# A change to a kernel

A Trainium2 kernel in raw Bass. Each change is traced through the code before it is run; then its result is given, and at the end why.

## The inputs

From the reference program:

~~~python
D_MODEL = 1024
BATCH = 1
SEQ = 256
DEPTH = 2
N_A_LAYERS = DEPTH // 2
N_B_LAYERS = DEPTH - N_A_LAYERS
EPS = 1e-6
D_FF = 2816
FFN_RES = 0.5
HGRN_HEADS = 8
HGRN_EXPAND = 128
HGRN_F_DIM = HGRN_HEADS * HGRN_EXPAND
HGRN_V_HEAD = D_MODEL // HGRN_HEADS
HGRN_CHUNK = 64
HGRN_IN_DIM = 2 * HGRN_F_DIM + 2 * D_MODEL
DIFF_HEADS = 8
DIFF_HEAD_DIM = D_MODEL // (2 * DIFF_HEADS)
DIFF_V_DIM = 2 * DIFF_HEAD_DIM
DIFF_Q_DIM = 2 * DIFF_HEADS * DIFF_HEAD_DIM
DIFF_KV_DIM = 2 * DIFF_HEADS * DIFF_HEAD_DIM + DIFF_HEADS * DIFF_V_DIM
Q_BLOCK = 128
N_BUCKETS = 32
MAX_DISTANCE = 128
kernel_name = "yoco_hgrn2_diffattn_macaron"
_drawn_inputs = setup_inputs
def setup_inputs(seed: int = 0) -> dict:
    key = jax.random.key(seed)
    ks = jax.random.split(key, 16)
    f32 = jnp.float32
    def nrm(k, shape, fan_in):
        return jax.random.normal(k, shape, f32) * fan_in ** -0.5
    def gain(k, shape):
        return 1.0 + 0.02 * jax.random.normal(k, shape, f32)
    return {
        "x": jax.random.normal(ks[0], (BATCH, SEQ, D_MODEL), f32),
        "norm_w": gain(ks[1], (DEPTH, 3, D_MODEL)),
        "ffn_w_in": nrm(ks[2], (DEPTH, 2, D_MODEL, 2 * D_FF), D_MODEL),
        "ffn_w_out": nrm(ks[3], (DEPTH, 2, D_FF, D_MODEL), D_FF),
        "hgrn_w_in": nrm(ks[4], (N_A_LAYERS, D_MODEL, HGRN_IN_DIM), D_MODEL),
        "hgrn_lower_bounds": 0.1 * jax.random.normal(ks[5], (DEPTH, HGRN_F_DIM), f32),
        "hgrn_gnorm_w": gain(ks[6], (N_A_LAYERS, HGRN_V_HEAD)),
        "hgrn_w_out": nrm(ks[7], (N_A_LAYERS, D_MODEL, D_MODEL), D_MODEL),
        "kv_norm_w": gain(ks[8], (D_MODEL,)),
        "w_kv": nrm(ks[9], (D_MODEL, DIFF_KV_DIM), D_MODEL),
        "rel_bias": 0.5 * jax.random.normal(ks[10], (N_BUCKETS, DIFF_HEADS), f32),
        "diff_w_q": nrm(ks[11], (N_B_LAYERS, D_MODEL, DIFF_Q_DIM), D_MODEL),
        "diff_lambda": 0.1 * jax.random.normal(ks[12], (N_B_LAYERS, 4, DIFF_HEAD_DIM), f32),
        "diff_subln_w": gain(ks[13], (N_B_LAYERS, DIFF_V_DIM)),
        "diff_w_out": nrm(ks[14], (N_B_LAYERS, D_MODEL, D_MODEL), D_MODEL),
        "final_norm_w": gain(ks[15], (D_MODEL,)),
    }
def setup_inputs(seed=0):
    import zlib
    import numpy as np
    out = dict(_drawn_inputs(seed))
    spreads = {}
    factors = {'hgrn_lower_bounds': 6.85,
     'hgrn_gnorm_w': 4.164,
     'kv_norm_w': 4.4,
     'diff_subln_w': 5.939,
     'final_norm_w': 2.862}
    for name, (base, spread) in spreads.items():
        noise = np.random.default_rng([zlib.crc32(name.encode()), seed]).standard_normal(out[name].shape)
        drawn = base * np.exp(spread * noise) if base else spread * noise
        out[name] = __import__('jax').numpy.asarray(drawn.astype(out[name].dtype))
    for name, factor in factors.items():
        out[name] = (out[name] * factor).astype(out[name].dtype)
    return out
~~~

## The kernel

This version passes the check below. Parts that the changes do not touch are left out, as marked.

~~~python
import math
import concourse.bass as bass
import numpy as np
from concourse import mybir
from concourse.alu_op_type import AluOpType as ALU
F32 = mybir.dt.float32
F32R = mybir.dt.float32r
U32 = mybir.dt.uint32
ACT = mybir.ActivationFunctionType
AX_X = mybir.AxisListType.X
ds = bass.ds
P = 128
EPS = 1e-6
MASKED = -3.0e38
CHUNK = 64
N_BUCKETS = 32
MAX_DISTANCE = 128
RING = 4
LOTS = 8
def shape_constants(T):
    ident = np.eye(P, dtype=np.float32)
    m, c = np.arange(P)[:, None], np.arange(P)[None, :]
# ... lines 23 to 29 left out
    bucket = np.where(rel < exact, rel, np.minimum(large, N_BUCKETS - 1))
    onehot = (np.arange(N_BUCKETS)[:, None] == bucket[None, :]).astype(np.float32)
    return {"c_ident": ident, "c_causal": causal, "c_resets": np.ascontiguousarray(resets),
            "c_onehot": onehot}
def trunk(nc, x, norm_w, ffn_w_in, ffn_w_out, hgrn_w_in, hgrn_lower_bounds, hgrn_gnorm_w,
          hgrn_w_out, kv_norm_w, w_kv, rel_bias, diff_w_q, diff_lambda, diff_subln_w,
          diff_w_out, final_norm_w, c_ident, c_causal, c_resets, c_onehot, out):
    _, T, D = x.shape
    F = ffn_w_out.shape[2]
    H = rel_bias.shape[1]
    KD, KF, TB = D // P, F // P, T // P
    NP_IN = F // 256
    NP_OUT = D // 256
    HP = H // 2
    DH = diff_lambda.shape[2]
    LAMBDA_INIT = 0.8 - 0.6 * math.exp(-0.3 * 1)
    assert T == 256 and D == 1024 and KF == 22 and H == 8 and DH == 64
    WHOLE = [(0, 4), (4, 4)]
    QUARTERS = [(0, [(0, 3), (3, 3)]), (6, [(0, 3), (3, 2)]),
                (11, [(0, 3), (3, 3)]), (17, [(0, 3), (3, 2)])]
    FFN_SLABS = 2 * NP_IN + 4 * NP_OUT
    S_FFN1 = 0
    S_HGRN = S_FFN1 + FFN_SLABS
    S_HOUT = S_HGRN + 4 * HP
    S_FFN2 = S_HOUT + NP_OUT
    S_KV = S_FFN2 + FFN_SLABS
    S_FFN3 = S_KV + 8
    S_DIFF = S_FFN3 + FFN_SLABS
    S_DOUT = S_DIFF + 4
    S_FFN4 = S_DOUT + NP_OUT
    S_END = S_FFN4 + FFN_SLABS
    FFNS = [(S_FFN1, 0), (S_FFN2, 1), (S_FFN3, 2), (S_FFN4, 3)]
    W_NORM = {0: 0, 1: KD, 2: 2 * KD, 3: 3 * KD, 4: 4 * KD, 5: 5 * KD, 6: 7 * KD}
    W_KV = 6 * KD
    W_LB = 8 * KD
    W_GN = 10 * KD
    W_SUB = W_GN + 1
    NCOL = W_SUB + 1
    VECTORS = [(norm_w.rearrange("l s (c p) -> (l s c) p", p=P), 0),
# ... lines 69 to 72 left out
    at = [16512]
    def place(name, shape, dt, offset=None):
        size = 4 * int(np.prod(shape[1:]))
        where = at[0] if offset is None else offset
        if offset is None:
            at[0] += -(-size // 32) * 32
        return nc.alloc_sbuf_tensor_at(name, list(shape), dt, offset=where), where
# ... lines 80 to 109 left out
    AX_, AY_ = at_hhi + 4 * KD * T, at_hlo + 4 * KD * T
    B2 = 4 * 512
    def scratch(name, shape, offset):
        return place(name, shape, F32, offset)[0]
# ... lines 114 to 126 left out
    state = scratch("state", [P, 2, 3, P], at_w + 512 + 5 * B2)
    fr, fg, kk, lg, bc, dm, dl, e0 = (
        scratch(n, [P, 2, T], at_z + j * B2) for j, n in enumerate(("fr", "fg", "kk", "lg", "bc", "dm", "dl", "e0")))
    e1, e2, e3, qr, sg, qq = (
        scratch(n, [P, 2, T], AX_ + j * B2) for j, n in enumerate(("e1", "e2", "e3", "qr", "sg", "qq")))
    qi, ki, kd, qe = (scratch(n, [P, 2, T], AY_ + j * B2) for j, n in enumerate(("qi", "ki", "kd", "qe")))
    o_sb = scratch("o_sb", [P, TB, 2, P], AY_ + 4 * B2)
    o_sq = scratch("o_sq", [P, TB, 2, P], AY_ + 5 * B2)
    bias = scratch("bias", [P, H, T], at_z)
    q_T = scratch("q_T", [P, 2 * HP, T], at_z + 8192)
    NS = P + T
    sc = scratch("sc", [P, 2, 2, NS], AX_)
    pr = scratch("pr", [P, 2, NS], AX_ + 4 * 4 * NS)
    pa = scratch("pa", [P, NS], AX_ + 6 * 4 * NS)
    p_T = scratch("p_T", [P, 2, NS], AY_)
    y_rows = scratch("y_rows", [P, TB, D], at_z)
    y_w = scratch("y_w", [P, KD, T], at_w)
    banks = [nc.alloc_psum_tensor(f"bank{b}", [P, 512], F32) for b in range(8)]
    bias_dram = nc.dram_tensor("bias_scratch", [H, T + P], F32, kind="Internal")
    bias_wide = nc.dram_tensor("bias_wide", [P, H * (T + P)], F32, kind="Internal")
    def sem(name):
        return nc.alloc_semaphore(name)
    lot_landed = [sem(f"lot_landed{j}") for j in range(LOTS)]
    hi_split, lo_split, slab_used = sem("hi_split"), sem("lo_split"), sem("slab_used")
    x_landed = [sem(f"x_landed{j}") for j in range(2)]
    vec_landed = [sem("vec_landed_sp"), sem("vec_landed_act")]
    ident_landed, hg_landed = sem("ident_landed"), sem("hg_landed")
    tab_landed, lam_landed = sem("tab_landed"), sem("lam_landed")
    ones_set, neg_set, aT_zeroed, brow_set = sem("ones_set"), sem("neg_set"), sem("aT_zeroed"), sem("brow_set")
    x_turned, vec_turned, cols_ready = sem("x_turned"), sem("vec_turned"), sem("cols_ready")
    brow_done, brow_ready, bias_stored, bias_widened, bias_landed = (
        sem("brow_done"), sem("brow_ready"), sem("bias_stored"), sem("bias_widened"), sem("bias_landed"))
    lb_step, lb_exp, lam_dot, lam_exp, lam_step = (
        sem("lb_step"), sem("lb_exp"), sem("lam_dot"), sem("lam_exp"), sem("lam_step"))
    resid_act = sem("resid_act")
    even_done, half_ready, resid_ready = sem("even_done"), sem("half_ready"), sem("resid_ready")
    xh_ready, xl_ready, kxh_ready, kxl_ready = (
        sem("xh_ready"), sem("xl_ready"), sem("kxh_ready"), sem("kxl_ready"))
    sumsq_step, stat_done, ms_ready, rstd_ready, diag_ready, rb_done, rb_ready = (
        sem("sumsq_step"), sem("stat_done"), sem("ms_ready"), sem("rstd_ready"), sem("diag_ready"),
        sem("rb_done"), sem("rb_ready"))
    gate_scaled, silu_ready, hid_ready, hidh_ready, hidl_ready = (
        sem("gate_scaled"), sem("silu_ready"), sem("hid_ready"), sem("hidh_ready"), sem("hidl_ready"))
    fr_ready, fsig_ready, f_ready, lg_ready, bc_ready, d_ready, k_ready = (
        sem("fr_ready"), sem("fsig_ready"), sem("f_ready"), sem("lg_ready"), sem("bc_ready"), sem("d_ready"), sem("k_ready"))
    qr_ready, qsig_ready, q_ready = sem("qr_ready"), sem("qsig_ready"), sem("q_ready")
    e_ready, ki_ready, kqd_ready = sem("e_ready"), sem("ki_ready"), sem("kqd_ready")
    coreA_done, kdr_ready, aT_ready, coreB_done, st_ready = (
        sem("coreA_done"), sem("kdr_ready"), sem("aT_ready"), sem("coreB_done"), sem("st_ready"))
    hv_ready, gsig_ready, hgate_ready = sem("hv_ready"), sem("gsig_ready"), sem("hgate_ready")
    o_done, o_ready, osq_ready, oss_ready, oms_ready, ors_ready, on_step = (
        sem("o_done"), sem("o_ready"), sem("osq_ready"), sem("oss_ready"), sem("oms_ready"), sem("ors_ready"), sem("on_step"))
    oT_done, oh_ready, ol_ready = sem("oT_done"), sem("oh_ready"), sem("ol_ready")
    kv_ready, qT_ready = sem("kv_ready"), sem("qT_ready")
    sc_done, sc_ready, nmx_ready, exp_ready, rcp_ready, rl_ready, pa_ready, pr_ready, pT_done, pT_ready = (
        sem("sc_done"), sem("sc_ready"), sem("nmx_ready"), sem("exp_ready"), sem("rcp_ready"), sem("rl_ready"),
        sem("pa_ready"), sem("pr_ready"), sem("pT_done"), sem("pT_ready"))
    yw_ready, y_turned, y_ready, y_stored = sem("yw_ready"), sem("y_turned"), sem("y_ready"), sem("y_stored")
    def fh(pair):
        return 2 * (pair % 2), 2 * (pair % 2) + 1
    def u_of(head, c):
        j = (c // 2) * 2 + head
        return banks[6 + c % 2][:, j * P:(j + 1) * P]
    def out_bank(m, c):
        return ((0, 1, 2, 3, 5, 6, 4, 7), (0, 1, 2, 3, 4, 6, 5, 7))[m][c]
    def turn_bank(m):
        return banks[(7, 5)[m]]
    block = nc.Block()
    block.__enter__()
    @block.sync
    def _(sp):
        def lot(s, i, b, src):
            m = 2 * s + b
            kc = src.shape[1]
            if m >= LOTS:
                sp.wait_ge(lo_split, m - LOTS + 1 + 8 * i)
            sp.dma_start(raw[:, m % LOTS, 0:kc, :], src).then_inc(lot_landed[m % LOTS], 16)
        def slab(s, i, w, k_first, lots, col):
            for b, (k0, kc) in enumerate(lots):
                lot(s, i, b, w[:, k_first + k0:k_first + k0 + kc, ds(col, 256)])
        def ffn(base, l, j):
            win = ffn_w_in[l, j].rearrange("(k p) n -> p k n", p=P)
            wout = ffn_w_out[l, j].rearrange("(k p) n -> p k n", p=P)
            def pair(s, i, col):
                slab(s, i, win, 0, WHOLE, col)
                slab(s + 1, i, win, 0, WHOLE, col + F)
            start = 0
            if base == 0:
                pair(0, 0, 0)
                slab(2, 0, win, 0, WHOLE, 256)
                sp.dma_start(table[:], rel_bias).then_inc(tab_landed, 16)
                sp.dma_start(onehot[:], c_onehot).then_inc(tab_landed, 16)
                sp.dma_start(lam_rows[:], diff_lambda[0].partition_broadcast(P)).then_inc(lam_landed, 16)
                sp.dma_start(causal[:], c_causal).then_inc(hg_landed, 16)
                sp.dma_start(resets[:], c_resets).then_inc(hg_landed, 16)
                slab(3, 0, win, 0, WHOLE, 256 + F)
                start = 2
            loops = (NP_IN - start) // 2
            with sp.Fori(0, loops) as i:
                pair(base + 2 * start, i, i * 512 + start * 256)
                pair(base + 2 * start + 2, i, i * 512 + (start + 1) * 256)
            if start + 2 * loops < NP_IN:
                pair(base + 2 * NP_IN - 2, 0, (NP_IN - 1) * 256)
            with sp.Fori(0, NP_OUT) as i:
                for q, (k_first, lots) in enumerate(QUARTERS):
                    slab(base + 2 * NP_IN + q, i, wout, k_first, lots, i * 256)
# ... lines 233 to 244 left out
        for dp in range(NP_OUT):
            slab(S_HOUT + dp, 0, who, 0, WHOLE, dp * 256)
        ffn(S_FFN2, 0, 1)
        wkv = w_kv.rearrange("(k p) n -> p k n", p=P)
# ... lines 249 to 266 left out
    def _(pe):
        mm = nc.tensor.matmul
        def three(o, whi, wlo, xhi, xlo, first, last):
            mm(o, whi, xhi, start=first, stop=False)
            mm(o, whi, xlo, start=False, stop=False)
            return mm(o, wlo, xhi, start=False, stop=last)
        def split_wait(s, i, b):
            pe.wait_ge(lo_split, 2 * s + b + 1 + 8 * i)
        def features(s, i, lots, outs, ahi, alo, k_first=0, first=True, last=True, act=None, middle=None):
            for g in range(2):
                for b, (k0, kc) in enumerate(lots):
                    if g == 0:
                        split_wait(s, i, b)
                    for k in range(k0, k0 + kc):
                        if act is not None and g == 0:
                            pe.wait_ge(act[0], act[1](k_first + k))
                        final = last and k == lots[-1][0] + lots[-1][1] - 1
                        wc = slice(g * P, (g + 1) * P)
                        ins = three(outs[g], w_hi[:, s % RING, k, wc], w_lo[:, s % RING, k, wc],
                                    ahi[:, k_first + k, :], alo[:, k_first + k, :],
                                    first and k == 0, final)
                if g == 0 and middle is not None:
                    ins.then_inc(middle, 1)
            ins.then_inc(slab_used, 1)
# ... lines 291 to 302 left out
        def two(bank):
            return [bank[:, 0:T], bank[:, T:2 * T]]
        def stat(r):
            pe.wait_ge(sumsq_step, 15 * r)
            for tb in range(TB):
                ins = mm(banks[4][:, tb:tb + 1], sumsq[:, tb * P:(tb + 1) * P], ones[:, 0:1],
                         start=True, stop=True)
            ins.then_inc(stat_done, 1)
        def spread(r):
            pe.wait_ge(diag_ready, r + 1)
            mm(banks[5][:, 0:T], ones[:], diag[:], start=True, stop=True).then_inc(rb_done, 1)
        def x_chunk(r):
            return (xl_ready, lambda k: 8 * r + k + 1)
        def ffn(base, f, r_in, r_out, stats):
            def pair(s, i, p, act=None, mid=()):
                g_bank, u_bank = fh(p)
                if p >= 2 or not isinstance(i, int):
                    pe.wait_ge(gate_scaled, NP_IN * f + p - 1 + 2 * i)
                features(s, i, WHOLE, two(banks[g_bank]), x_hi, x_lo, act=act)
                if mid and r_in:
                    stat(r_in)
                elif mid:
                    pe.wait_ge(tab_landed, 32)
                    mm(banks[3][0:H, 0:T], table[:], onehot[:], start=True, stop=True).then_inc(brow_done, 1)
                if p >= 2 or not isinstance(i, int):
                    pe.wait_ge(hid_ready, NP_IN * f + p - 1 + 2 * i)
                features(s + 1, i, WHOLE, two(banks[u_bank]), x_hi, x_lo)
                if mid:
                    spread(r_in)
            pair(base, 0, 0, act=x_chunk(r_in), mid=stats)
            if r_in == 0:
                pe.wait_ge(brow_ready, 1)
            pair(base + 2, 0, 1)
            with pe.Fori(0, 4) as i:
                pair(base + 4, i, 2)
                pair(base + 6, i, 3)
            pair(base + 20, 0, 10)
            sb = base + 2 * NP_IN
            def out_pair(s, i, c, wait):
                if wait:
                    pe.wait_ge(resid_ready, 8 * r_out + c + 1 - 4 + 1 + 2 * i)
                b = [banks[4 + c % 4][:, 0:T], banks[4 + (c + 1) % 4][:, 0:T]]
                for q, (k_first, lots) in enumerate(QUARTERS):
                    pe.wait_ge(hidl_ready, NP_IN * f + (NP_IN if q == 3 else NP_IN - 1))
                    features(s + q, i, lots, b, h_hi, h_lo, k_first=k_first, first=q == 0,
                             last=q == 3, middle=even_done if q == 3 else None)
            out_pair(sb, 0, 0, False)
            out_pair(sb + 4, 0, 2, False)
            out_pair(sb + 8, 0, 4, True)
            out_pair(sb + 12, 0, 6, True)
        def out_part(base, m, dp, g, k0, k1):
            o = banks[out_bank(m, 2 * dp + g)][:, 0:T]
            for k in range(k0, k1):
                if g == 0 and k % 4 == 0:
                    split_wait(base + dp, 0, k // 4)
                if g == 0:
                    pe.wait_ge(ol_ready, HP * m + k // 2 + 1)
                wc = slice(g * P, (g + 1) * P)
                ring = (base + dp) % RING
                ins = three(o, w_hi[:, ring, k, wc], w_lo[:, ring, k, wc], h_hi[:, k, :], h_lo[:, k, :],
                            k == 0, k == KD - 1)
            if k1 == KD:
                ins.then_inc(slab_used if g else even_done, 1)
        def mixer_out(base, m):
            for dp in range(NP_OUT):
                for g in range(2):
                    out_part(base, m, dp, g, KD - 2 if dp < NP_OUT - 1 else 0, KD)
        def turn_out(m, p):
            pe.wait_ge(on_step, (2 * (p + 1) if m == 0 else 2 * HP + p + 1))
            for head in range(2):
                for tb in range(TB):
                    ins = nc.tensor.transpose(turn_bank(m)[:, head * T + tb * P:head * T + (tb + 1) * P],
                                              o_sb[:, tb, head, :], ident[:])
            ins.then_inc(oT_done, 1)
        pe.wait_ge(ident_landed, 16)
        for c in range(KD):
            if c == 2:
                for q in range(2):
                    pe.wait_ge(vec_landed[q], 16 * 3)
                nc.tensor.transpose(banks[0][:, 0:NCOL], vec_rows[0:NCOL, :], ident[0:NCOL, 0:NCOL]).then_inc(vec_turned, 1)
            if c % 4 == 0:
                pe.wait_ge(x_landed[c // 4], 16)
            for tb in range(TB):
                ins = nc.tensor.transpose(banks[4 + c // 2][:, (c % 2) * T + tb * P:(c % 2) * T + (tb + 1) * P],
                                          x_rows[:, tb, c * P:(c + 1) * P], ident[:])
            if c % 2:
                ins.then_inc(x_turned, 1)
        pe.wait_ge(ones_set, 1)
        pe.wait_ge(cols_ready, 1)
        ffn(S_FFN1, 0, 0, 1, True)
        def core_a(i, after=True):
            pe.wait_ge(kqd_ready, i + 1)
            pe.wait_ge(ki_ready, i + 1)
            if after:
                pe.wait_ge(o_ready, i)
            for tb in range(TB):
                for head in range(2):
                    nc.tensor.transpose(banks[4][:, (2 * tb + head) * P:(2 * tb + head + 1) * P],
                                        kd[:, head, tb * P:(tb + 1) * P], ident[:])
            for head in range(2):
                for tb in range(TB):
                    t = slice(tb * P, (tb + 1) * P)
                    ins = mm(banks[5][:, (2 * head + tb) * P:(2 * head + tb + 1) * P], ki[:, head, t],
                             qi[:, head, t], start=True, stop=True)
            ins.then_inc(coreA_done, 1)
        def core_b(i):
            pe.wait_ge(kdr_ready, i + 1)
            pe.wait_ge(hv_ready, i + 1)
            for head in range(2):
                for c in range(3):
                    tok = slice(CHUNK * (c % 2), CHUNK * (c % 2) + CHUNK)
                    ins = mm(u_of(head, c), kd_rows[tok, c // 2, head, :],
                             hv[tok, c // 2, head * P:(head + 1) * P], start=True, stop=True)
            ins.then_inc(coreB_done, 1)
        def core_c(i):
            pe.wait_ge(aT_ready, i + 1)
            pe.wait_ge(st_ready, 6 * (i + 1))
            for tb in range(TB):
                for head in range(2):
                    lo = (2 * tb + head) * P
                    ins = mm(banks[4][:, lo:lo + P], a_T[:, head, tb, :], hv[:, tb, head * P:(head + 1) * P],
                             start=True, stop=tb == 0)
                    for c in (2 * tb, 2 * tb + 1):
                        if c:
                            rows = slice(CHUNK * (c % 2), CHUNK * (c % 2) + CHUNK)
                            ins = mm(banks[4][rows, lo:lo + P], qe[:, head, c * CHUNK:(c + 1) * CHUNK],
                                     state[:, head, c - 1, :], start=False, stop=True, skip_group_check=tb == 0)
            ins.then_inc(o_done, 1)
        features(S_HGRN, 0, WHOLE, two(banks[0]), x_hi, x_lo, act=x_chunk(1))
        stat(1)
        features(S_HGRN + 1, 0, WHOLE, two(banks[1]), x_hi, x_lo)
        spread(1)
        tokens(S_HGRN + 2, 0, banks[2], x_hi, x_lo)
        tokens(S_HGRN + 3, 0, banks[3], x_hi, x_lo)
        pe.wait_ge(fr_ready, 1)
        features(S_HGRN + 4, 0, WHOLE, two(banks[0]), x_hi, x_lo)
        core_a(0, after=False)
        def head_pair(s, i, n, last):
            pe.wait_ge(qr_ready, i + n)
            features(s + 1, i, WHOLE, two(banks[1]), x_hi, x_lo)
            core_b(i + n - 1)
            tokens(s + 2, i, banks[2], x_hi, x_lo)
            core_c(i + n - 1)
            pe.wait_ge(hgate_ready, i + n)
            tokens(s + 3, i, banks[3], x_hi, x_lo)
            if not last:
                pe.wait_ge(fr_ready, i + n + 1)
                features(s + 4, i, WHOLE, two(banks[0]), x_hi, x_lo)
                turn_out(0, i + n - 1)
                core_a(i + n)
        with pe.Fori(0, HP - 2) as i:
            head_pair(S_HGRN + 4, i, 1, False)
        last = HP - 1
        head_pair(S_HGRN + 4 * last, 0, last, True)
        turn_out(0, last - 1)
        pe.wait_ge(qr_ready, HP)
        out_part(S_HOUT, 0, 0, 0, 0, KD - 2)
        core_a(last)
        out_part(S_HOUT, 0, 0, 1, 0, KD - 2)
        core_b(last)
        pe.wait_ge(hgate_ready, HP)
        out_part(S_HOUT, 0, 1, 0, 0, KD - 2)
        core_c(last)
        out_part(S_HOUT, 0, 1, 1, 0, KD - 2)
        for g in range(2):
            out_part(S_HOUT, 0, 2, g, 0, KD - 2)
        turn_out(0, last)
        mixer_out(S_HOUT, 0)
        ffn(S_FFN2, 1, 2, 3, True)
        for j in range(8):
            if j >= 4:
                pe.wait_ge(kv_ready, j - 3)
            if j < 4:
                features(S_KV + j, 0, WHOLE, two(banks[j % 4]), kx_hi, kx_lo,
                         act=(kxl_ready, lambda k: k + 1) if j == 0 else None)
            else:
                tokens(S_KV + j, 0, banks[j % 4], kx_hi, kx_lo)
            if j == 0:
                stat(3)
            if j == 1:
                spread(3)
        pe.wait_ge(kv_ready, 8)
        ffn(S_FFN3, 2, 3, 4, False)
        def scores(h):
            pe.wait_ge(qT_ready, 2 if h < 4 else 4)
            if h >= 2:
                pe.wait_ge(sc_ready, 4 * (h - 1))
            rows = slice(DH * (h % 2), DH * (h % 2) + DH)
            for m in range(2):
                bank = banks[2 * (h % 2) + m]
                n = m * HP + h // 2
                mm(bank[:, 0:P], q_T[rows, n, 0:P], k_T[rows, n, 0:P], start=True, stop=True)
                ins = mm(bank[:, P:NS], q_T[rows, n, P:T], k_T[rows, n, 0:T], start=True, stop=True)
            ins.then_inc(sc_done, 1)
        def turn_probs(h):
            pe.wait_ge(pr_ready, 2 * (h + 1))
            for j in range(3):
                ins = nc.tensor.transpose(banks[4][:, j * P:(j + 1) * P], pr[:, h % 2, j * P:(j + 1) * P], ident[:])
            ins.then_inc(pT_done, 1)
        def values(h):
# ... lines 503 to 511 left out
            if h % 2:
                ins.then_inc(o_done, 1)
        for j in range(4):
            features(S_DIFF + j, 0, WHOLE, two(banks[j]), x_hi, x_lo,
                     act=x_chunk(4) if j == 0 else None)
            if j == 0:
                stat(4)
# ... lines 519 to 532 left out
        for dp in range(NP_OUT - 1):
            for g in range(2):
                out_part(S_DOUT, 1, dp, g, 0, KD - 2)
        mixer_out(S_DOUT, 1)
        ffn(S_FFN4, 3, 5, 6, True)
# ... lines 538 to 545 left out
    def _(act):
        A = nc.scalar.activation
        def split(s, i, lots):
            for b, (k0, kc) in enumerate(lots):
                split_lot(2 * s + b, i, k0, kc)
        def split_lot(m, i, k0, kc):
            s = m // 2
            act.wait_ge(lot_landed[m % LOTS], 16 * (m // LOTS + 1) + 16 * i)
            if m % 2 == 0 and s >= RING:
                act.wait_ge(slab_used, s - RING + 1 + 4 * i)
            A(w_hi[:, s % RING, k0:k0 + kc, :], raw[:, m % LOTS, 0:kc, :], ACT.Copy).then_inc(hi_split, 1)
# ... lines 557 to 564 left out
        def ffn(base, f, r_out):
            def pair(s, i, p, lots_g=WHOLE, lots_u=WHOLE):
                split(s + 4, i, lots_g)
                act.wait_ge(gate_scaled, NP_IN * f + p + 1 + 2 * i)
                A(gate_s[:, p % 2, :], gate_s[:, p % 2, :], ACT.Silu).then_inc(silu_ready, 1)
                split(s + 5, i, lots_u)
                act.wait_ge(hid_ready, NP_IN * f + p + 1 + 2 * i)
                A(h_hi[:, ds(2 * p + 4 * i, 2), :], gate_s[:, p % 2, :].rearrange("p (c t) -> p c t", c=2),
                  ACT.Copy).then_inc(hidh_ready, 1)
            pair(base, 0, 0)
            with act.Fori(0, 4) as i:
                pair(base + 2, i, 1)
                pair(base + 4, i, 2)
            pair(base + 18, 0, 9, QUARTERS[0][1], QUARTERS[1][1])
            pair(base + 20, 0, 10, QUARTERS[2][1], QUARTERS[3][1])
            sb = base + 2 * NP_IN
            def out_pair(s, i, dp, lots4):
                for q in range(3):
                    if lots4[q]:
                        split(s + 4 + q, i, lots4[q])
                for g in range(2):
                    if r_out < 6:
                        x_high(r_out, 2 * dp + g, i, 2)
                if lots4[3]:
                    split(s + 7, i, lots4[3])
            with act.Fori(0, NP_OUT - 1) as i:
                out_pair(sb, i, 0, [q[1] for q in QUARTERS])
            nxt = sb + 4 * NP_OUT
            out_pair(nxt - 4, 0, NP_OUT - 1, [WHOLE if nxt + q < S_END else None for q in range(4)])
        def mixer_out(base, r_out):
            for c in range(KD):
                x_high(r_out, c)
                if c == KD - 3:
                    split(base + RING, 0, WHOLE)
            for q in range(1, RING):
                split(base + RING + q, 0, WHOLE)
        def o_square(n):
            act.wait_ge(o_ready, n)
            A(o_sq[:], o_sb[:], ACT.Square).then_inc(osq_ready, 1)
        def o_high(m, n, p, w):
            act.wait_ge(oT_done, n)
            A(h_hi[:, ds(2 * p, 2), :], turn_bank(m)[:].rearrange("p (c t) -> p c t", c=2), ACT.Copy,
              scale=w).then_inc(oh_ready, 1)
        def x_first(c):
            A(x_hi[:, c, :], resid[:, c, :], ACT.Copy,
              scale=cols[:, c + W_NORM[0]:c + W_NORM[0] + 1]).then_inc(xh_ready, 1)
# ... lines 611 to 629 left out
        act.wait_ge(resid_ready, 8)
        x_first(4)
        x_first(5)
        split_lot(1, 0, 4, 4)
        resid_chunks(3)
        split(1, 0, WHOLE)
        for tb in range(TB):
            ins = A(x_rows[:, tb, :], x_rows[:, tb, :], ACT.Square, accum_out=m_sq[:, tb:tb + 1])
        ins.then_inc(stat_done, 1)
        for s in range(2, 4):
            split(s, 0, WHOLE)
        act.wait_ge(lb_step, 2)
        A(lb_tmp[:, 2:4, :], lb_tmp[:, 0:2, :], ACT.Exp).then_inc(lb_exp, 1)
        act.wait_ge(lam_dot, 1)
        A(lam4[:, 2:4], lam4[:, 0:2], ACT.Exp).then_inc(lam_exp, 1)
        act.wait_ge(brow_ready, 1)
        act.wait_ge(brow_set, 1)
        act.dma_start(bias_dram[:, :], bias_rows[:]).then_inc(bias_stored, 16)
        ffn(S_FFN1, 0, 1)
        act.wait_ge(bias_stored, 16)
        act.dma_start(bias_wide[:, :], bias_dram.ap().rearrange("h r -> (h r)").partition_broadcast(P)
                      ).then_inc(bias_widened, 16)
        def head_pair(s, i, prev, first):
            n = i + (0 if first else prev + 1)
            split(s + 4, i, WHOLE)
            act.wait_ge(fr_ready, n + 1)
            A(fg[:], fr[:], ACT.Sigmoid).then_inc(fsig_ready, 1)
            split(s + 5, i, WHOLE)
            act.wait_ge(qr_ready, n + 1)
            A(sg[:], qr[:], ACT.Sigmoid).then_inc(qsig_ready, 1)
            act.wait_ge(f_ready, n + 1)
            A(lg[:], fg[:], ACT.Ln).then_inc(lg_ready, 1)
            act.wait_ge(d_ready, n + 1)
            A(e2[:], dm[:], ACT.Exp, scale=-1.0).then_inc(e_ready, 1)
            A(e3[:], dl[:], ACT.Exp).then_inc(e_ready, 1)
            A(e1[:], dm[:], ACT.Exp).then_inc(e_ready, 1)
            A(e0[:], bc[:], ACT.Exp).then_inc(e_ready, 1)
            split(s + 6, i, WHOLE)
            if not first:
                o_square(i + prev + 1)
            split(s + 7, i, WHOLE)
            act.wait_ge(slab_used, s + 4 + 4 * i)
            if not first:
                act.wait_ge(on_step, 2 * (i + prev + 1))
            for tb in range(TB):
                ins = A(hgate[:, tb, :], banks[3][:, tb * 256:(tb + 1) * 256], ACT.Sigmoid, scale=r_col[:, tb:tb + 1])
            ins.then_inc(gsig_ready, 1)
            if not first:
                o_high(0, i + prev + 1, i + prev, cols[:, W_GN:W_GN + 1])
        head_pair(S_HGRN, 0, -1, True)
        with act.Fori(0, HP - 1) as i:
            head_pair(S_HGRN + 4, i, 0, False)
        o_square(HP)
        o_high(0, HP, HP - 1, cols[:, W_GN:W_GN + 1])
        mixer_out(S_HOUT, 2)
        ffn(S_FFN2, 1, 3)
        for j in range(8):
            split(S_KV + j + 4, 0, WHOLE)
        ffn(S_FFN3, 2, 4)
        act.wait_ge(bias_widened, 16)
        act.dma_start(bias[:], bass.AP(bias_wide, P - 1, [[H * (T + P) - 1, P], [T + P, H], [1, T]])
                      ).then_inc(bias_landed, 16)
        def exps(h):
            act.wait_ge(nmx_ready, h + 1)
            if h >= 1:
                act.wait_ge(rcp_ready, h)
            for m in range(2):
                for blk, (a, b) in enumerate(((0, P), (P, NS))):
                    j = 2 * m + blk
                    ins = A(sc[:, h % 2, m, a:b], sc[:, h % 2, m, a:b], ACT.Exp, bias=neg_mx[:, j:j + 1],
                            accum_out=p_sum[:, j:j + 1])
            ins.then_inc(exp_ready, 1)
        for j in range(3):
            split(S_DIFF + j + 4, 0, WHOLE)
        exps(0)
        split(S_DIFF + 7, 0, WHOLE)
        for h in range(H):
# ... lines 707 to 710 left out
            if h % 2:
                act.wait_ge(o_done, HP + h // 2 + 1)
                if h >= 3:
                    act.wait_ge(oT_done, HP + h // 2)
# ... lines 715 to 725 left out
    def _(dve):
        V = nc.vector
        def split(s, i, lots):
            for b, (k0, kc) in enumerate(lots):
                split_lot(2 * s + b, i, k0, kc)
        def split_lot(m, i, k0, kc):
            s = m // 2
            dve.wait_ge(hi_split, m + 1 + 8 * i)
            V.tensor_tensor(w_lo[:, s % RING, k0:k0 + kc, :], raw[:, m % LOTS, 0:kc, :],
                            w_hi[:, s % RING, k0:k0 + kc, :].bitcast(F32), ALU.subtract).then_inc(lo_split, 1)
# ... lines 736 to 744 left out
        def bcast(ap):
            return ap[:].unsqueeze(1).to_broadcast([P, 2, T])
        def pair_ap(ap):
            return ap.rearrange("p (c t) -> p c t", c=2)
        def ms(r):
            dve.wait_ge(stat_done, r + 1)
            V.tensor_scalar(m_sq, banks[4][:, 0:2] if r else m_sq, 1.0 / D, EPS, ALU.mult, ALU.add).then_inc(ms_ready, 1)
        def diagonal(r):
            dve.wait_ge(rstd_ready, r + 1)
            for tb in range(TB):
                ins = V.tensor_scalar(diag[:, tb * P:(tb + 1) * P], ident[:], r_col[:, tb:tb + 1], None, ALU.mult)
            ins.then_inc(diag_ready, 1)
        def rb_copy(r):
            dve.wait_ge(rb_done, r + 1)
            V.tensor_copy(rstd_b[:], banks[5][:, 0:T]).then_inc(rb_ready, 1)
        def ffn(base, f, r_in, r_out, stats, n_rb):
            def pair(s, i, p, lots_g=WHOLE, lots_u=WHOLE, first=False):
                if first and stats:
                    if r_in:
                        ms(r_in)
                    split(s + 4, i, lots_g)
                    if r_in:
                        diagonal(r_in)
                    rb_copy(r_in)
                    dve.wait_ge(rb_ready, n_rb)
                dve.wait_ge(slab_used, s + 1 + 4 * i)
                g_bank, u_bank = fh(p)
                V.tensor_tensor(pair_ap(gate_s[:, p % 2, :]), pair_ap(banks[g_bank][:]), bcast(rstd_b),
                                ALU.mult).then_inc(gate_scaled, 1)
                if not (first and stats):
                    split(s + 4, i, lots_g)
                dve.wait_ge(slab_used, s + 2 + 4 * i)
                dve.wait_ge(silu_ready, NP_IN * f + p + 1 + 2 * i)
                V.tensor_tensor(gate_s[:, p % 2, :], gate_s[:, p % 2, :], banks[u_bank][:],
                                ALU.mult).then_inc(hid_ready, 1)
                split(s + 5, i, lots_u)
                dve.wait_ge(hidh_ready, NP_IN * f + p + 1 + 2 * i)
                hh = h_hi[:, ds(2 * p + 4 * i, 2), :]
                V.tensor_tensor(h_lo[:, ds(2 * p + 4 * i, 2), :], pair_ap(gate_s[:, p % 2, :]), hh.bitcast(F32),
                                ALU.subtract).then_inc(hidl_ready, 1)
            pair(base, 0, 0, first=True)
            with dve.Fori(0, 4) as i:
                pair(base + 2, i, 1)
                pair(base + 4, i, 2)
            pair(base + 18, 0, 9, QUARTERS[0][1], QUARTERS[1][1])
            pair(base + 20, 0, 10, QUARTERS[2][1], QUARTERS[3][1])
            sb = base + 2 * NP_IN
            def chunk(s, c, g, done):
                done()
                V.scalar_tensor_tensor(half_out[:, g, :], banks[4 + c % 4][:, 0:T], 0.5, rstd_b[:], ALU.mult,
                                       ALU.mult).then_inc(half_ready, 1)
                dve.wait_ge(half_ready, 8 * f + c + 1)
                V.tensor_tensor(resid[:, c, :], resid[:, c, :], half_out[:, g, :], ALU.add).then_inc(resid_ready, 1)
                if r_out < 6:
                    x_low(r_out, c)
                else:
                    dve.wait_ge(resid_ready, 8 * r_out + c + 1)
                    V.tensor_scalar(y_w[:, c, :], resid[:, c, :], cols[:, W_NORM[6] + c:W_NORM[6] + c + 1], None,
                                    ALU.mult).then_inc(yw_ready, 1)
            for dp in range(NP_OUT):
                s = sb + 4 * dp
                nxt = [(q, s + 4 + q, QUARTERS[q][1] if dp < NP_OUT - 1 else WHOLE) for q in range(4)]
                for q, ns, lots in nxt[:3]:
                    if ns < S_END:
                        split(ns, 0, lots)
                chunk(s, 2 * dp, 0, lambda: dve.wait_ge(even_done, NP_OUT * (r_out - 1) + dp + 1))
                chunk(s, 2 * dp + 1, 1, lambda: dve.wait_ge(slab_used, s + 4))
                if nxt[3][1] < S_END:
                    split(nxt[3][1], 0, nxt[3][2])
        def mixer_out(base, m, r_out):
            for c in range(KD):
# ... lines 816 to 819 left out
                V.tensor_tensor(resid[:, c, :], resid[:, c, :], banks[out_bank(m, c)][:, 0:T], ALU.add).then_inc(resid_ready, 1)
                if c not in (0, KD - 2):
                    x_low(r_out, c - 1)
                if c == KD - 3:
# ... lines 824 to 828 left out
        def o_norm(n, gated):
            dve.wait_ge(osq_ready, n)
            V.tensor_reduce(o_ss.rearrange("p (b h) -> p b h", b=TB), o_sq[:], AX_X, ALU.add).then_inc(oss_ready, 1)
            dve.wait_ge(oss_ready, n)
            V.tensor_scalar(o_ms, o_ss, 1.0 / P, EPS, ALU.mult, ALU.add).then_inc(oms_ready, 1)
        def o_scale(n, gated, n_step):
            dve.wait_ge(ors_ready, n)
            rs = o_rs.unsqueeze(2).to_broadcast([P, 4, P])
            flat = o_sb[:].rearrange("p b h e -> p (b h) e")
            V.tensor_tensor(flat, flat, rs, ALU.mult).then_inc(on_step, 1)
            if gated:
                dve.wait_ge(on_step, n_step - 1)
                V.tensor_tensor(o_sb[:].rearrange("p b h e -> p b (h e)"), o_sb[:].rearrange("p b h e -> p b (h e)"),
                                hgate[:], ALU.mult).then_inc(on_step, 1)
        def o_low(m, n, p, w):
            dve.wait_ge(oh_ready, n)
            V.scalar_tensor_tensor(h_lo[:, ds(2 * p, 2), :], pair_ap(turn_bank(m)[:]), w,
                                   h_hi[:, ds(2 * p, 2), :].bitcast(F32), ALU.mult, ALU.subtract).then_inc(ol_ready, 1)
        def resid_chunks(j):
            dve.wait_ge(x_turned, j + 1)
            for c in (2 * j, 2 * j + 1):
                V.tensor_copy(resid[:, c, :], banks[4 + j][:, (c % 2) * T:(c % 2 + 1) * T]).then_inc(resid_ready, 2)
# ... lines 851 to 891 left out
        dve.wait_ge(lam_step, 1)
        V.tensor_scalar(neg_lam, neg_lam, -LAMBDA_INIT, None, ALU.add).then_inc(lam_step, 1)
        V.tensor_scalar(sub_w, cols[:, W_SUB:W_SUB + 1], 1.0 - LAMBDA_INIT, None, ALU.mult).then_inc(lam_step, 1)
        ffn(S_FFN1, 0, 0, 1, True, 1)
        dve.wait_ge(hg_landed, 32)
# ... lines 897 to 899 left out
        def by_chunk(ap):
            return ap[:].rearrange("p h (c j) -> p (h c) j", j=CHUNK)
        def a_evac(n):
            dve.wait_ge(coreA_done, n + 1)
            V.tensor_copy(kd_rows[:].rearrange("p b h e -> p (b h e)"), banks[4][:]).then_inc(kdr_ready, 1)
            V.copy_predicated(a_T[:].rearrange("p h b e -> p (h b) e"),
                              causal[:].bitcast(U32).unsqueeze(1).to_broadcast([P, 4, P]),
                              banks[5][:].rearrange("p (j e) -> p j e", j=4)).then_inc(aT_ready, 1)
        def b_evac(n):
# ... lines 909 to 911 left out
            for c in (1, 2):
                for head in range(2):
                    dve.wait_ge(st_ready, 6 * n + 2 * c + head - 1)
                    V.scalar_tensor_tensor(state[:, head, c, :], state[:, head, c - 1, :],
                                           e0[:, head, c * CHUNK + CHUNK - 1:c * CHUNK + CHUNK],
                                           u_of(head, c), ALU.mult, ALU.add).then_inc(st_ready, 1)
        def c_evac(n):
            dve.wait_ge(o_done, n + 1)
            V.tensor_copy(o_sb[:].rearrange("p b h e -> p (b h e)"), banks[4][:]).then_inc(o_ready, 1)
        def head_pair(s, i, prev, first):
            n = i + (0 if first else prev + 1)
            pv = None if first else i + prev
            if first:
                ms(1)
                split(s + 4, i, WHOLE)
                diagonal(1)
                rb_copy(1)
                dve.wait_ge(rb_ready, 2)
            dve.wait_ge(slab_used, s + 1 + 4 * i)
            V.tensor_tensor(fr[:], pair_ap(banks[0][:]), bcast(rstd_b), ALU.mult).then_inc(fr_ready, 1)
            if not first:
                split(s + 4, i, WHOLE)
                a_evac(pv)
            dve.wait_ge(slab_used, s + 2 + 4 * i)
            V.tensor_tensor(qr[:], pair_ap(banks[1][:]), bcast(rstd_b), ALU.mult).then_inc(qr_ready, 1)
            split(s + 5, i, WHOLE)
            if not first:
                b_evac(pv)
            dve.wait_ge(fsig_ready, n + 1)
            for head in range(2):
                hc = 2 * n + head
                ins = V.tensor_scalar(fg[:, head, :], fg[:, head, :], small[:, ds(hc + 16, 1)], small[:, ds(hc + 8, 1)],
                                      ALU.mult, ALU.add)
            ins.then_inc(f_ready, 1)
            dve.wait_ge(f_ready, n + 1)
            V.tensor_scalar(kk[:], fg[:], -1.0, 1.0, ALU.mult, ALU.add).then_inc(k_ready, 1)
            dve.wait_ge(lg_ready, n + 1)
            V.tensor_tensor_scan(bc[:].rearrange("p h t -> p (h t)"), resets[:], lg[:].rearrange("p h t -> p (h t)"),
                                 0.0, ALU.mult, ALU.add).then_inc(bc_ready, 1)
            dve.wait_ge(bc_ready, n + 1)
            b3 = by_chunk(bc)
            V.tensor_tensor(by_chunk(dm), b3, b3[:, :, CHUNK // 2 - 1:CHUNK // 2].to_broadcast([P, 8, CHUNK]), ALU.subtract)
            V.tensor_tensor(by_chunk(dl), b3[:, :, CHUNK - 1:CHUNK].to_broadcast([P, 8, CHUNK]), b3, ALU.subtract).then_inc(d_ready, 1)
            split(s + 6, i, WHOLE)
            if not first:
                c_evac(pv)
            dve.wait_ge(slab_used, s + 3 + 4 * i)
            for tb in range(TB):
                ins = V.tensor_scalar(hv[:, tb, :], banks[2][:, tb * 256:(tb + 1) * 256], r_col[:, tb:tb + 1], None, ALU.mult)
            ins.then_inc(hv_ready, 1)
            if not first:
                o_norm(pv + 1, True)
            dve.wait_ge(e_ready, 4 * n + 1)
            dve.wait_ge(k_ready, n + 1)
            V.tensor_tensor(ki[:], kk[:], e2[:], ALU.mult).then_inc(ki_ready, 1)
            if not first:
                o_scale(pv + 1, True, 2 * (pv + 1))
            split(s + 7, i, WHOLE)
            dve.wait_ge(gsig_ready, n + 1)
            for tb in range(TB):
                ins = V.scalar_tensor_tensor(hgate[:, tb, :], banks[3][:, tb * 256:(tb + 1) * 256], r_col[:, tb:tb + 1],
                                             hgate[:, tb, :], ALU.mult, ALU.mult)
            ins.then_inc(hgate_ready, 1)
            if not first:
                o_low(0, pv + 1, pv, cols[:, W_GN:W_GN + 1])
        head_pair(S_HGRN, 0, -1, True)
        with dve.Fori(0, HP - 1) as i:
            head_pair(S_HGRN + 4, i, 0, False)
        last = HP - 1
        a_evac(last)
        b_evac(last)
        c_evac(last)
        o_norm(HP, True)
        dve.wait_ge(hgate_ready, HP)
        o_scale(HP, True, 2 * HP)
        o_low(0, HP, last, cols[:, W_GN:W_GN + 1])
        mixer_out(S_HOUT, 0, 2)
        ffn(S_FFN2, 1, 2, 3, True, 3)
        ms(3)
        split(S_KV + 4, 0, WHOLE)
        diagonal(3)
        rb_copy(3)
        dve.wait_ge(rb_ready, 4)
        for j in range(8):
            dve.wait_ge(slab_used, S_KV + j + 1)
            if j < 4:
                V.tensor_tensor(k_T[:, 2 * j:2 * j + 2, :], pair_ap(banks[j % 4][:]), bcast(rstd_b), ALU.mult).then_inc(kv_ready, 1)
            else:
                for tb in range(TB):
                    ins = V.tensor_scalar(v_all[:, tb, (j - 4) * 256:(j - 3) * 256], banks[j % 4][:, tb * 256:(tb + 1) * 256],
                                          r_col[:, tb:tb + 1], None, ALU.mult)
                ins.then_inc(kv_ready, 1)
            if j > 0:
                split(S_KV + j + 4, 0, WHOLE)
        ffn(S_FFN3, 2, 3, 4, False, 4)
        def add_bias(h):
# ... lines 1008 to 1014 left out
            dve.wait_ge(sc_ready, 4 * (h + 1))
            V.tensor_scalar(neg_mx, neg_mx, -1.0, None, ALU.mult).then_inc(nmx_ready, 1)
        def q_evac(j):
            n = (0, HP, 2, HP + 2)[j]
            dve.wait_ge(slab_used, S_DIFF + j + 1)
            V.scalar_tensor_tensor(q_T[:, n:n + 2, :], pair_ap(banks[j][:]), DH ** -0.5, bcast(rstd_b),
                                   ALU.mult, ALU.mult).then_inc(qT_ready, 1)
# ... lines 1022 to 1036 left out
        for h in range(H):
# ... lines 1038 to 1041 left out
            dve.wait_ge(rcp_ready, h + 1)
            V.tensor_scalar(p_rl[:, 0:2], p_rcp[:, 2:4], neg_lam, None, ALU.mult).then_inc(rl_ready, 1)
            for blk, (a, b) in enumerate(((0, P), (P, NS))):
                V.tensor_scalar(pa[:, a:b], sc[:, h % 2, 0, a:b], p_rcp[:, blk:blk + 1], None, ALU.mult).then_inc(pa_ready, 1)
            dve.wait_ge(rl_ready, h + 1)
            dve.wait_ge(pa_ready, 2 * (h + 1))
# ... lines 1048 to 1055 left out
        o_norm(2 * HP, False)
        o_scale(2 * HP, False, 0)
        o_low(1, 2 * HP, HP - 1, sub_w)
        mixer_out(S_DOUT, 1, 5)
        ffn(S_FFN4, 3, 5, 6, True, 6)
        ms(6)
        dve.wait_ge(y_turned, 1)
        dve.wait_ge(rstd_ready, 7)
        dve.wait_ge(y_ready, 2)
        for half in range(2):
            V.tensor_scalar(y_rows[:, 1, half * 512:(half + 1) * 512], banks[2 + half][:], r_col[:, 1:2], None,
                            ALU.mult).then_inc(y_ready, 1)
    @block.gpsimd
    def _(pool):
        G = nc.gpsimd
        G.memset(ones[:], 1.0).then_inc(ones_set, 1)
        G.memset(neg_half, -0.5).then_inc(neg_set, 1)
        G.memset(bias_rows[:, T:T + P], MASKED).then_inc(brow_set, 1)
        G.memset(a_T[:], 0.0).then_inc(aT_zeroed, 1)
        pool.wait_ge(neg_set, 1)
        def stats(r):
            pool.wait_ge(resid_ready, 8 * r + 1)
            G.tensor_tensor(sumsq[:], resid[:, 0, :], resid[:, 0, :], ALU.mult).then_inc(sumsq_step, 1)
            with pool.Fori(1, KD) as c:
                pool.wait_ge(resid_ready, c + 8 * r + 1)
                pool.wait_ge(sumsq_step, c * 2 + 15 * r - 16)
                G.tensor_tensor(square[:], resid[:, ds(c, 1), :], resid[:, ds(c, 1), :], ALU.mult).then_inc(sumsq_step, 1)
                pool.wait_ge(sumsq_step, c * 2 + 15 * r - 15)
                G.tensor_tensor(sumsq[:], sumsq[:], square[:], ALU.add).then_inc(sumsq_step, 1)
            pool.wait_ge(ms_ready, r + 1)
            G.tensor_tensor(r_col, m_sq, neg_half[:, 0:2], ALU.pow).then_inc(rstd_ready, 1)
        def o_rstd(n):
            pool.wait_ge(oms_ready, n)
            G.tensor_tensor(o_rs, o_ms, neg_half, ALU.pow).then_inc(ors_ready, 1)
        def head_pair(n, prev):
            pool.wait_ge(qsig_ready, n + 1)
            G.tensor_tensor(qq[:], qr[:], sg[:], ALU.mult).then_inc(q_ready, 1)
            pool.wait_ge(e_ready, 4 * n + 2)
            pool.wait_ge(k_ready, n + 1)
            if prev is not None:
                pool.wait_ge(o_done, prev + 1)
            G.tensor_tensor(kd[:], kk[:], e3[:], ALU.mult)
            pool.wait_ge(e_ready, 4 * n + 3)
            pool.wait_ge(q_ready, n + 1)
            G.tensor_tensor(qi[:], qq[:], e1[:], ALU.mult)
            pool.wait_ge(e_ready, 4 * n + 4)
            G.tensor_tensor(qe[:], qq[:], e0[:], ALU.mult).then_inc(kqd_ready, 1)
            if prev is not None:
                o_rstd(prev + 1)
        pool.wait_ge(ms_ready, 1)
        G.tensor_tensor(r_col, m_sq, neg_half[:, 0:2], ALU.pow).then_inc(rstd_ready, 1)
        stats(1)
        head_pair(0, None)
        with pool.Fori(1, HP) as n:
            head_pair(n, n - 1)
        o_rstd(HP)
        for r in (2, 3, 4):
            stats(r)
        for p in range(HP):
            o_rstd(HP + p + 1)
        stats(5)
        stats(6)
    block.__exit__(None, None, None)
_INS = ["x", "norm_w", "ffn_w_in", "ffn_w_out", "hgrn_w_in", "hgrn_lower_bounds", "hgrn_gnorm_w", "hgrn_w_out",
        "kv_norm_w", "w_kv", "rel_bias", "diff_w_q", "diff_lambda", "diff_subln_w", "diff_w_out", "final_norm_w"]
def kernel(**inputs):
    import concourse.bacc as _bacc
    from concourse.bass_utils import run_bass_kernel_spmd as _run
    nc = _bacc.Bacc("TRN2", target_bir_lowering=False, num_devices=1)
    arrays, args = {}, []
    given = {name: np.ascontiguousarray(inputs[name]) for name in _INS}
    given.update(shape_constants(given["x"].shape[1]))
    for name, a in given.items():
        arrays[f"in_{name}"] = a
        args.append(nc.dram_tensor(f"in_{name}", a.shape, mybir.dt.from_np(a.dtype), kind="ExternalInput").ap())
    shape = given["x"].shape
    args.append(nc.dram_tensor("out_y", shape, F32, kind="ExternalOutput").ap())
    trunk(nc, *args)
    r = _run(nc, [arrays], core_ids=[0])
    return r.results[0]["out_y"]
~~~

## The check

Each version is built for the chip and then run in the instruction-level simulator with its race detector on. The run must end, and the outputs must be finite and agree with the reference within bounds. A version can fail by a data race, a semaphore race, a deadlock, NaN or inf, wrong values, a read of memory that it has not written, or a refusal by the build. The simulator fills memory that was never written with NaN and refuses most reads of bytes that still belong to an earlier tile.

## Change 1, to the kernel above

~~~diff
--- before.py
+++ after.py
@@ -170,7 +170,7 @@
     fr_ready, fsig_ready, f_ready, lg_ready, bc_ready, d_ready, k_ready = (
         sem("fr_ready"), sem("fsig_ready"), sem("f_ready"), sem("lg_ready"), sem("bc_ready"), sem("d_ready"), sem("k_ready"))
     qr_ready, qsig_ready, q_ready = sem("qr_ready"), sem("qsig_ready"), sem("q_ready")
-    e_ready, ki_ready, kqd_ready = sem("e_ready"), sem("ki_ready"), sem("kqd_ready")
+    e_ready, ki_ready, kqi_ready, qe_ready = sem("e_ready"), sem("ki_ready"), sem("kqi_ready"), sem("qe_ready")
     coreA_done, kdr_ready, aT_ready, coreB_done, st_ready = (
         sem("coreA_done"), sem("kdr_ready"), sem("aT_ready"), sem("coreB_done"), sem("st_ready"))
     hv_ready, gsig_ready, hgate_ready = sem("hv_ready"), sem("gsig_ready"), sem("hgate_ready")
@@ -391,7 +391,7 @@
         pe.wait_ge(cols_ready, 1)
         ffn(S_FFN1, 0, 0, 1, True)
         def core_a(i, after=True):
-            pe.wait_ge(kqd_ready, i + 1)
+            pe.wait_ge(kqi_ready, i + 1)
             pe.wait_ge(ki_ready, i + 1)
             if after:
                 pe.wait_ge(o_ready, i)
@@ -416,6 +416,7 @@
             ins.then_inc(coreB_done, 1)
         def core_c(i):
             pe.wait_ge(aT_ready, i + 1)
+            pe.wait_ge(qe_ready, i + 1)
             pe.wait_ge(st_ready, 6 * (i + 1))
             for tb in range(TB):
                 for head in range(2):
@@ -454,11 +455,13 @@
             head_pair(S_HGRN + 4, i, 1, False)
         last = HP - 1
         head_pair(S_HGRN + 4 * last, 0, last, True)
+        pe.wait_ge(qr_ready, HP)
+        out_part(S_HOUT, 0, 0, 0, 0, KD - 4)
         turn_out(0, last - 1)
-        pe.wait_ge(qr_ready, HP)
-        out_part(S_HOUT, 0, 0, 0, 0, KD - 2)
+        out_part(S_HOUT, 0, 0, 1, 0, KD - 4)
         core_a(last)
-        out_part(S_HOUT, 0, 0, 1, 0, KD - 2)
+        for g in range(2):
+            out_part(S_HOUT, 0, 0, g, KD - 4, KD - 2)
         core_b(last)
         pe.wait_ge(hgate_ready, HP)
         out_part(S_HOUT, 0, 1, 0, 0, KD - 2)
@@ -663,10 +666,12 @@
             A(e2[:], dm[:], ACT.Exp, scale=-1.0).then_inc(e_ready, 1)
             A(e3[:], dl[:], ACT.Exp).then_inc(e_ready, 1)
             A(e1[:], dm[:], ACT.Exp).then_inc(e_ready, 1)
+            if not first:
+                act.wait_ge(qe_ready, i + prev + 1)
             A(e0[:], bc[:], ACT.Exp).then_inc(e_ready, 1)
-            split(s + 6, i, WHOLE)
             if not first:
                 o_square(i + prev + 1)
+            split(s + 6, i, WHOLE)
             split(s + 7, i, WHOLE)
             act.wait_ge(slab_used, s + 4 + 4 * i)
             if not first:
@@ -952,7 +957,6 @@
             b3 = by_chunk(bc)
             V.tensor_tensor(by_chunk(dm), b3, b3[:, :, CHUNK // 2 - 1:CHUNK // 2].to_broadcast([P, 8, CHUNK]), ALU.subtract)
             V.tensor_tensor(by_chunk(dl), b3[:, :, CHUNK - 1:CHUNK].to_broadcast([P, 8, CHUNK]), b3, ALU.subtract).then_inc(d_ready, 1)
-            split(s + 6, i, WHOLE)
             if not first:
                 c_evac(pv)
             dve.wait_ge(slab_used, s + 3 + 4 * i)
@@ -966,6 +970,7 @@
             V.tensor_tensor(ki[:], kk[:], e2[:], ALU.mult).then_inc(ki_ready, 1)
             if not first:
                 o_scale(pv + 1, True, 2 * (pv + 1))
+            split(s + 6, i, WHOLE)
             split(s + 7, i, WHOLE)
             dve.wait_ge(gsig_ready, n + 1)
             for tb in range(TB):
@@ -1089,19 +1094,21 @@
             G.tensor_tensor(o_rs, o_ms, neg_half, ALU.pow).then_inc(ors_ready, 1)
         def head_pair(n, prev):
             pool.wait_ge(qsig_ready, n + 1)
+            if prev is not None:
+                pool.wait_ge(qe_ready, prev + 1)
             G.tensor_tensor(qq[:], qr[:], sg[:], ALU.mult).then_inc(q_ready, 1)
             pool.wait_ge(e_ready, 4 * n + 2)
             pool.wait_ge(k_ready, n + 1)
             if prev is not None:
-                pool.wait_ge(o_done, prev + 1)
+                pool.wait_ge(coreA_done, prev + 1)
             G.tensor_tensor(kd[:], kk[:], e3[:], ALU.mult)
             pool.wait_ge(e_ready, 4 * n + 3)
             pool.wait_ge(q_ready, n + 1)
-            G.tensor_tensor(qi[:], qq[:], e1[:], ALU.mult)
+            G.tensor_tensor(qi[:], qq[:], e1[:], ALU.mult).then_inc(kqi_ready, 1)
             pool.wait_ge(e_ready, 4 * n + 4)
-            G.tensor_tensor(qe[:], qq[:], e0[:], ALU.mult).then_inc(kqd_ready, 1)
             if prev is not None:
                 o_rstd(prev + 1)
+            G.tensor_tensor(qe[:], qq[:], e0[:], ALU.mult).then_inc(qe_ready, 1)
         pool.wait_ge(ms_ready, 1)
         G.tensor_tensor(r_col, m_sq, neg_half[:, 0:2], ALU.pow).then_inc(rstd_ready, 1)
         stats(1)
~~~

### Trace

1. Hunks in order.
 - Semaphores: `kqd_ready` becomes `kqi_ready` and `qe_ready`.
 - `core_a` waits on `kqi_ready`; `core_c` gains a wait on `qe_ready`.
 - PE tail: the `qr_ready` wait and a k=0..3 part of chunk 0 come before `turn_out(0, last - 1)`. Chunk 1's k=0..3 follows, then `core_a(last)`, then k=4..5 for both (banks 0, 1, 7, 4, 5).
 - ACT: `qe_ready` wait before the write of `e0`; `o_square` moves ahead of `split(s + 6)`.
 - DVE: `split(s + 6)` moves from before `c_evac` to after `o_scale`.
 - Pool: `qe_ready` wait before `qq`; `kd` waits on `coreA_done` instead of `o_done`; `qi` increments `kqi_ready`; `qe` moves behind `o_rstd` and increments `qe_ready`.

2. Names and counts. No printed line still uses `kqd_ready`. Each new semaphore rises once per Pool `head_pair`, so 1..4 over HP=4. `core_a(i)` and `core_c(i)` ask for i+1, both reachable at i=0 and i=3. ACT in its loop has prev=0 and n=i+1, asking `qe_ready` ≥ i+1 = n: 1, 2, 3. Pool asks prev+1 = n: 1, 2, 3. Roughly a hundred semaphores are allocated, against the 256 on the core, of which some are reserved.

3. Does `kqi_ready` cover `kd`? `kd` is written just before `qi` on Pool with no increment. The Trainium skill (GPSIMD Engine Reference) says an instruction completes when all eight cores have finished, and each core takes its share of N+1 only after its share of N. Completion of `qi` therefore includes `kd`. `ki` has its own wait.

4. Is `kd` overwritten too early? `kd(n)` waits `coreA_done` ≥ n. The transposes that read `kd(n-1)` and the matmuls that read `qi(n-1)` precede the incrementing matmul in PE order. Both writes are safe.

5. `qe(n)` against the matmuls of `core_c(n-1)`, which `o_done` used to guard. Pool now runs `o_rstd(prev + 1)` first, waiting `oms_ready` ≥ n. DVE raises that in `o_norm(n)`, after `c_evac(n-1)` waited `o_done` ≥ n. At n=1: o_done 1, c_evac(0), o_ready 1, o_square, osq_ready 1, oms_ready 1, then `qe(1)`. The read is ordered before the write. In the other direction, `core_c(n)` waits `qe_ready` ≥ n+1 explicitly.

6. `e0` readers. Pool's `qe(n-1)` is covered by the new ACT wait. DVE's reads of `e0(n-1)` in the printed part of `b_evac(n-1)` precede `dl`, whose `d_ready` n+1 ACT awaited. The opposite direction needs care: DVE's read of `e0(pv)` was formerly ordered after ACT through `kqd_ready` and `coreA_done`, and `kqi_ready` implies only `e_ready` 4n+3. Another path exists: DVE in `head_pair(pv)` waits `gsig_ready` ≥ pv+1, and ACT issues that Sigmoid after `e0(pv)` on its strict FIFO. `b_evac(pv)` comes later on DVE, and `b_evac(last)` follows the whole loop. Ordered.

7. Other buffers that leaned on the old semaphore. `qq(n)` waits for `qe(n-1)`. `qr`, `sg`, `kk`, `e3` and `e1` of pair n-1 have their Pool reads at or before `qi(n-1)`. DVE reaches its new writes of `qr` and `kk` after `a_evac(n-1)`, which waited coreA_done n, hence kqi n. ACT's `sg`, `e3` and `e1` come after `qr_ready` n+1, which also follows `a_evac`. `bc` is rewritten by DVE only after `lg_ready`, and ACT's Ln follows its `e0` read of the old `bc`.

8. Do the moved splits keep ring order? ACT and DVE both still go s+4, s+5, s+6, s+7, so the counts behind `hi_split` and `lo_split` are unchanged. The w ring slot for s+6 is guarded by `slab_used` ≥ s+3 on ACT, and DVE's `w_lo` follows `hi_split`. SP refills raw only after `lo_split`, which now rises later, with the same thresholds.

9. Cycle hunt, n=0. ACT writes e2, e3, e1, e0 with no new wait, then splits slab 6. DVE writes `ki`, then splits 6 and 7, needing slabs 2 and 3 used, which PE does without slab 6. PE then does features(4) and `core_a(0)`.

10. Cycle hunt, n=1. PE: features(5), core_b(0), tokens(6), core_c(0), tokens(7), features(8), turn_out(0), core_a(1). Slabs 5 to 7 were split in pair 0, slab 8 at the start of pair 1. core_c(0) needs qe_ready 1, whose Pool path in pair 0 has no `o_rstd`. ACT's `e0(1)` waits the same count. Pool in pair 1 has `coreA_done` 1, then e_ready 7 and 8, then oms_ready 1. DVE o_norm(1) needs o_square(1), which needs c_evac(0). DVE's `o_scale(1)` needs ors_ready 1, which Pool gives before `qe(1)`. None of these waits on slab 10 (s+6).
 For n=3 the same chain holds with o_done 3, oms_ready 3 and qe_ready 3; ACT's split of slab 18 needs slab 14 consumed, which PE does before core_c(2).

11. PE tail. After `head_pair(..., last, True)`, `qr_ready` ≥ 4 shows banks 0 and 1 have been evacuated by DVE; it needs coreA_done 3 and slab 13 used, both behind PE. `out_part(...,0,0,0,0,4)` waits S_HOUT lot 0, split early in pair 3, and `ol_ready` 1 and 2. `ol_ready` 2 comes at the end of DVE pair 2 from turn_out(1), issued in PE's loop trip i=1. It does not need turn_out(2), now placed after it.
 g=1 repeats k=0..3, already waited for. The later k=4,5 wait lot 1 and `ol_ready` 3, which need turn_out(2), already issued, and hgate(3) on DVE, which does not need core_a(3). Both are satisfiable.

12. Accumulation and banks in the tail. Bank 0 starts at k=0 and bank 1 at its own k=0; core_a(3) starts groups only in banks 4 and 5, so no zero region of banks 0 or 1 is cleared. The k sets 0..3, 4..5 and then 6..7 from `mixer_out` (printed call unchanged) cover 0..7 once. No `slab_used` increment is added, since k1 is never KD.
 turn_out(2) writes bank 7 after on_step 6, which follows b_evac(2)'s reads on DVE. core_b(3) rewrites bank 7 after kdr_ready 4, which follows o_low of pair 3, itself after o_high. o_sb is read by turn_out(2) before core_c(3), hence before c_evac(3).

13. Finding, as a forecast: no fault emerged. The riskiest new access is `qe` written without the `o_done` wait; `pool.wait_ge(oms_ready, n)` inside `o_rstd` closes it. Next is DVE's read of `e0`, closed by `dve.wait_ge(gsig_ready, n + 1)`. The arithmetic is unchanged, so values should match. The kernel is expected to pass.

Verdict before the run: it passes the check (chance of passing: 92 in 100).

### Result

The version passed the check.

## Why change 1 passed

A near version failed with a data race:

~~~text
RaceCondition: Single-core race (core 0)
WRITE(e0_92) without proper synchronization with prior op READ(e0_92) which is Pool instruction #30, but this WRITE is only synchronized with Pool instructions through #29.
Prior Instruction I-10458 :  PL TensorTensor wait:S[e_ready]>=4 out=[dt.float32@qe_102_set:[[512, 128], [1, 512]]] in=[dt.float32@qq_98_set:[[512, 128], [1, 512]], dt.float32@e0_92_set:[[512, 128], [1, 512]]] op=AluOpType.mult  update:S[qe_ready]++1
Current Instruction I-7856 : ACT Activation out=[dt.float32@e0_92_set:[[512, 128], [1, 512]]] in=[dt.float32@bc_89_set:[[512, 128], [1, 512]], 0, 1, 0] func=ActivationFunctionType.Exp  update:S[e_ready]++1
~~~

From that version to this one:

~~~diff
--- before.py
+++ after.py
@@ -667,4 +667,6 @@
             A(e3[:], dl[:], ACT.Exp).then_inc(e_ready, 1)
             A(e1[:], dm[:], ACT.Exp).then_inc(e_ready, 1)
+            if not first:
+                act.wait_ge(qe_ready, i + prev + 1)
             A(e0[:], bc[:], ACT.Exp).then_inc(e_ready, 1)
             if not first:
~~~

The weakest place is ACT's rewrite of the single buffer `e0`, which Pool reads in `G.tensor_tensor(qe[:], qq[:], e0[:], ALU.mult)`. Before the change that multiply incremented `kqd_ready`. `core_a` waited for it, then `coreA_done` let `a_evac` run, and DVE's later `qr_ready` and `d_ready` released ACT, so the next `e0` followed the read.

Now `core_a` waits for `kqi_ready`, raised by `qi`, which Pool issues before `qe`: directly before it in pair 0, and with the `ALU.pow` instruction of `o_rstd` standing between them in pairs 1 to 3. The old chain therefore covers Pool only through `qi`. The new line `act.wait_ge(qe_ready, i + prev + 1)` restores the edge: with prev=0 it asks 1, 2, 3 before `e0` of pairs 1, 2, 3, exactly the values left by `qe` of pairs 0, 1, 2.

The near version lacks only that wait. Its message names the read as I-10458, wait `e_ready`>=4, so pair 0's `qe`, Pool #30. The write is the Exp I-7856, reading `bc`, covered only "through #29", likely `qi`. The rule comes from the message and the code: a write must be ordered after the completion of the last read, and an increment on an earlier Pool instruction does not show that a later one has finished.

The wait closes no cycle: pair 0's `qe` needs only `e_ready` 4 and inputs already made, and later ones need `oms_ready` from the pair they belong to.

On a chip. No chip run of this version is shown, and a pass in the simulator leaves that open.

The trace in hindsight. The forecast was right. Step 6 decided it: the `e0` rewrite is "covered by the new ACT wait", with the counts 1, 2, 3 from step 2. Step 13 ranked the `qe` write as the riskiest access and did not rank the `e0` rewrite, which is the one the near run shows; its own closures hold.

Step 6 used only the printed part of `b_evac`. The pass settles, for the simulator, the doubts over the moved splits, the split accumulation in banks 0 and 1, and the tail order.

To carry over. When one completion semaphore is split so that consumers are released by an earlier Pool instruction, list every buffer the later instruction still reads and check that each rewriter, on any engine, is still ordered after the completion of that later instruction.
